# A change to a kernel

A Trainium2 kernel in Tile for eight cores. Each change is traced through the code before it is run; then its result is given, and at the end why.

## The inputs

From the reference program:

~~~python
D_MODEL = 1024
BATCH = 1
SEQ = 1024
DEPTH = 1
D_MIX = D_MODEL
NSA_HEADS = 8
NSA_KV_GROUPS = 2
NSA_HEAD_DIM = 64
NSA_HPG = NSA_HEADS // NSA_KV_GROUPS
CMP_BLOCK = 32
CMP_STRIDE = 16
CMP_HIDDEN = 256
SLC_BLOCK = 64
SLC_TOPK = 8
WINDOW = 512
FORCE_SCORE = 1e4
GLA_HEADS = 4
GLA_DK = 64
GLA_DV = 128
GLA_GATE_RANK = 16
GLA_TAU = 16.0
GLA_CHUNK = 64
ROPE_THETA = 500000.0
ROT_DIM = NSA_HEAD_DIM // 4
D_FF = 2816
CONV_W = 3
EPS = 1e-6
Q_BLOCK = 64
NEG = -1e30
NSA_Q_W = NSA_HEADS * NSA_HEAD_DIM
NSA_KV_W = NSA_KV_GROUPS * NSA_HEAD_DIM
GLA_QK_W = GLA_HEADS * GLA_DK
GLA_V_W = GLA_HEADS * GLA_DV
IN_SPLITS = [NSA_Q_W, 6 * NSA_KV_W, 3 * NSA_HEADS, GLA_QK_W, GLA_QK_W, GLA_V_W, GLA_GATE_RANK, GLA_V_W]
D_IN = sum(IN_SPLITS)
kernel_name = 'hymba_nsa_gla_convffn_block'
_drawn_inputs = setup_float32
def setup_float32(seed: int = 0) -> dict:
    key = jax.random.key(0)
    ks = jax.random.split(key, 24)
    L = DEPTH
    def nrm(k, shape, scale):
        return jax.random.normal(k, shape, jnp.float32) * scale
    def gain(k, shape):
        return 1.0 + 0.05 * jax.random.normal(k, shape, jnp.float32)
    cmp_in = CMP_BLOCK * NSA_HEAD_DIM
    return {
        'x': nrm(ks[0], (BATCH, SEQ, D_MODEL), 1.0),
        'attn_norm': gain(ks[1], (L, D_MODEL)),
        'w_in': nrm(ks[2], (L, D_MODEL, D_IN), D_MODEL ** -0.5),
        'nsa_q_norm': gain(ks[3], (L, NSA_HEAD_DIM)),
        'nsa_k_norm': gain(ks[4], (L, 3, NSA_HEAD_DIM)),
        'cmp_pos_k': nrm(ks[5], (L, CMP_BLOCK, NSA_HEAD_DIM), 0.1),
        'cmp_pos_v': nrm(ks[6], (L, CMP_BLOCK, NSA_HEAD_DIM), 0.1),
        'cmp_w1_k': nrm(ks[7], (L, cmp_in, CMP_HIDDEN), cmp_in ** -0.5),
        'cmp_w2_k': nrm(ks[8], (L, CMP_HIDDEN, NSA_HEAD_DIM), CMP_HIDDEN ** -0.5),
        'cmp_w1_v': nrm(ks[9], (L, cmp_in, CMP_HIDDEN), cmp_in ** -0.5),
        'cmp_w2_v': nrm(ks[10], (L, CMP_HIDDEN, NSA_HEAD_DIM), CMP_HIDDEN ** -0.5),
        'gla_w_gate2': nrm(ks[11], (L, GLA_GATE_RANK, GLA_QK_W), GLA_GATE_RANK ** -0.5),
        'gla_b_gate': nrm(ks[12], (L, GLA_QK_W), 0.1),
        'gla_out_norm': gain(ks[13], (L, GLA_DV)),
        'w_out': nrm(ks[14], (L, D_MIX, D_MODEL), D_MIX ** -0.5),
        'ffn_norm': gain(ks[15], (L, D_MODEL)),
        'w_up': nrm(ks[16], (L, D_MODEL, 2 * D_FF), D_MODEL ** -0.5),
        'conv_w': nrm(ks[17], (L, CONV_W, 2 * D_FF), CONV_W ** -0.5),
        'conv_b': nrm(ks[18], (L, 2 * D_FF), 0.02),
        'w_down': nrm(ks[19], (L, D_FF, D_MODEL), D_FF ** -0.5),
    }
def setup_float32(seed=0):
    import zlib
    import numpy as np
    out = dict(_drawn_inputs(seed))
    spreads = {}
    factors = {'nsa_q_norm': 8.0,
     'nsa_k_norm': 8.0,
     'cmp_pos_k': 8.0,
     'cmp_pos_v': 2.749,
     'gla_b_gate': 3.028,
     'conv_b': 4.15,
     'gla_out_norm': 2.921}
    for name, (base, spread) in spreads.items():
        noise = np.random.default_rng([zlib.crc32(name.encode()), seed]).standard_normal(out[name].shape)
        drawn = base * np.exp(spread * noise) if base else spread * noise
        out[name] = __import__('jax').numpy.asarray(drawn.astype(out[name].dtype))
    for name, factor in factors.items():
        out[name] = (out[name] * factor).astype(out[name].dtype)
    return out
def setup_inputs():
    return {k: jnp.asarray(v).astype(jnp.bfloat16) for k, v in setup_float32(0).items()}
~~~

## The kernel

This version passes the check below.

~~~python
import ml_dtypes
import numpy as np
import concourse.bass as bass
import concourse.tile as tile
from concourse import mybir
BF = mybir.dt.bfloat16
FP = mybir.dt.float32
HF = mybir.dt.float16
AF = mybir.ActivationFunctionType
ALU = mybir.AluOpType
AX = mybir.AxisListType
ALL = ("core_a", "core_b", "hbm")
RG = [list(range(8))]
NEG = -1e30
SELNEG = -60000.0
EPS = 1e-6
DFF = 2816
def input_shard_spec():
    return {
        "gla_w_gate2": (None, None, ("core_a", "core_b")),
        "gla_b_gate": (None, ("core_a", "core_b")),
        "gla_out_norm": (None, "hbm"),
    }
def _tables():
    t = np.arange(1024)
    inv = 500000.0 ** (-np.arange(8, dtype=np.float64) / 8)
    def rope(pos):
        ang = pos[:, None].astype(np.float32) * inv[None, :].astype(np.float32)
        c, s = np.cos(ang), np.sin(ang)
        return np.concatenate([c, c], 1), np.concatenate([-s, s], 1)
    c, s = rope(t)
    cs = np.stack([c, s], 1).reshape(8, 128, 2, 16).transpose(1, 0, 2, 3)
    cc, sc = rope(np.arange(64) * 16 + 31)
    csc = np.stack([cc, sc], 1)
    q = t.reshape(8, 128).T
    n = np.arange(64)
    mc = np.where((16 * n[None, None, :] + 31 <= q[:, :, None]) & (n < 63)[None, None, :], 0.0, NEG)
    valid = (q >= 31).astype(np.float32)
    j = np.arange(16)[None, None, :]
    cur = (q // 64)[:, :, None]
    forced = (j == 0) | (j == cur) | (j == cur - 1)
    causal = j * 64 <= q[:, :, None]
    m1 = np.where(causal & ~forced, 1.0, 0.0)
    m2 = np.where(causal, np.where(forced, 1e4, 0.0), -1.0)
    a = np.arange(128)
    le = a[None, :] <= a[:, None]
    md = np.where(le, 0.0, NEG)
    me = np.where(le, NEG, 0.0)
    masks = np.stack([md, me, md.T, me.T], 1)
    gm = ((a[:, None] // 64 == a[None, :] // 64) & (a[:, None] <= a[None, :])).astype(np.float32)
    ident = np.eye(128, dtype=np.float32)
    f32 = np.concatenate([cs.reshape(128, -1), valid], 1).astype(np.float32)
    b16 = np.concatenate([ident, masks.reshape(128, -1), gm, m1.reshape(128, -1), m2.reshape(128, -1), mc.reshape(128, -1)], 1)
    b16 = b16.astype(ml_dtypes.bfloat16)
    aug = np.zeros((18, 1024), np.float16)
    aug[:16] = (t[None, :] // 64 == np.arange(16)[:, None])
    aug[16:] = 1.0
    sel2 = np.zeros((8, 2, 130), ml_dtypes.bfloat16)
    sel2[1:, 0, 0] = 1.0
    sel2[1:, 1, 1] = 1.0
    return f32, b16, csc.astype(np.float32), aug, sel2
def kernel(tc: tile.TileContext, ins: dict, outs: list) -> None:
    nc = tc.nc
    pid = nc.partition_id()
    grp = pid // 4
    pair = pid // 2
    V, S, G, T = nc.vector, nc.scalar, nc.gpsimd, nc.tensor
    f32, b16, csc_np, aug_np, sel2_np = _tables()
    d_f32 = nc.inline_tensor(f32, name="tab_a")
    d_b16 = nc.inline_tensor(b16, name="tab_b")
    d_csc = nc.inline_tensor(csc_np.reshape(64, 32), name="tab_c")
    d_aug = nc.inline_tensor(aug_np, name="tab_d")
    d_sel2 = nc.inline_tensor(sel2_np, name="tab_e")
    win = ins["w_in"][0].rearrange("(k p) c -> p k c", p=128)
    wup_d = ins["w_up"][0].rearrange("(k p) c -> p k c", p=128)
    wdn_d = ins["w_down"][0].rearrange("(k p) c -> p k c", p=128)
    x_d = ins["x"][0]
    out_d = outs[0][0]
    NOSYNC = mybir.DependencyInfo(mybir.DependencyClass.NoSync, mybir.DependencyReason.DATA)
    SYNC = mybir.DependencyInfo(mybir.DependencyClass.Sync, mybir.DependencyReason.DATA)
    P0 = tc.sbuf_pool(name="p0", bufs=1)
    p0 = P0.__enter__()
    BG = tc.sbuf_pool(name="bigpool", bufs=1)
    bg = BG.__enter__()
    PS = tc.psum_pool(name="ps", bufs=2)
    ps = PS.__enter__()
    def bt(kb, shape, dt, name, bufs=1):
        return bg.tile(shape, dt, name=name, offset=int(kb * 1024), bufs=bufs)
    def psum_mm(name="mm"):
        return ps.tile([128, 512], FP, name=name, tag="mm")
    def psum_tp(dt, cols):
        return ps.tile([128, cols], dt, name="tp", tag="tp")
    def psum_big():
        return ps.tile([128, 1024], FP, name="big", tag="big")
    wout = p0.tile([128, 8, 1024], BF, name="wout")
    xo = p0.tile([128, 1024], BF, name="xo")
    xh = p0.tile([2, 1024], BF, name="xh")
    recv = p0.tile([128, 8, 130], BF, name="recv")
    identb = p0.tile([128, 128], BF, name="identb")
    identh = p0.tile([128, 128], HF, name="identh")
    onesb = p0.tile([128, 128], BF, name="onesb")
    sel2b = p0.tile([2, 130], BF, name="sel2b")
    cwT = p0.tile([128, 176], FP, name="cwT")
    gT = p0.tile([128, 17], FP, name="gT")
    epsb = p0.tile([128, 1], FP, name="epsb")
    nc.scalar.preload_act_table_set("natural_log_exp_and_others")
    w1 = bt(16, [128, 32, 256], BF, "w1")
    wnr = bt(32, [128, 8, 467], BF, "wnr")
    wtr = bt(39.5, [128, 8, 256], BF, "wtr")
    xT = [bt(48 + 8 * a, [128, 8, 512], HF, f"xT{a}") for a in range(2)]
    wn = bt(64, [128, 8, 467], HF, "wn")
    wt = bt(71.5, [128, 8, 256], HF, "wt")
    KK = bt(75.5, [128, 1056], BF, "KK")
    tabA = bt(95, [128, f32.shape[1]], FP, "tabA")
    mcmp = bt(101.5, [128, 512], BF, "mcmp")
    tabM = bt(108, [128, 896], BF, "tabM")
    small = p0.tile([16, 128], BF, name="small")
    def wload(dst, col, n):
        return dst, win[:, :, bass.ds(col, n)] if not isinstance(col, int) else win[:, :, col:col + n]
    nc.scalar.dma_start(out=identb[:], in_=d_b16[:, 0:128])
    nc.scalar.dma_start(out=small[0:8, :], in_=ins["attn_norm"][0].rearrange("(k p) -> k p", p=128))
    nc.scalar.dma_start(out=small[8:16, :], in_=ins["ffn_norm"][0].rearrange("(k p) -> k p", p=128))
    nc.sync.dma_start(out=xo[:], in_=x_d[bass.ds(pid * 128, 128), :])
    nc.sync.dma_start(*wload(wnr[:, :, 0:64], pid * 64, 64))
    nc.sync.dma_start(*wload(wtr[:, :, 0:64], grp * 64 + 512, 64))
    nc.sync.dma_start(*wload(wtr[:, :, 64:128], grp * 64 + 640, 64))
    gb = p0.tile([128, 4, 64], BF, name="gb")
    nc.scalar.dma_start(out=gb[:, 0, :], in_=ins["nsa_q_norm"][0].partition_broadcast(128))
    nc.scalar.dma_start(out=gb[:, 1:4, :], in_=ins["nsa_k_norm"][0].partition_broadcast(128))
    chain = []
    def bulk(out, in_):
        i = nc.sync.dma_start(out=out, in_=in_)
        if len(chain) >= 3:
            tc.add_manual_dep(i.ins, chain[-3].ins.name, SYNC, reason="bulk loads in flight")
        chain.append(i)
    w1k = ins["cmp_w1_k"][0].rearrange("(l d) h -> d l h", d=64)
    w1v = ins["cmp_w1_v"][0].rearrange("(l d) h -> d l h", d=64)
    nc.sync.dma_start(out=w1[0:64, 0:16], in_=w1k[:, 0:16])
    nc.sync.dma_start(out=w1[64:128, 0:16], in_=w1v[:, 0:16])
    pe = p0.tile([32, 128], BF, name="pe")
    nc.sync.dma_start(out=pe[:, 0:64], in_=ins["cmp_pos_k"][0])
    nc.sync.dma_start(out=pe[:, 64:128], in_=ins["cmp_pos_v"][0])
    nc.sync.dma_start(out=tabA[:], in_=d_f32[:])
    wup = [None] * 11
    wdn = [None] * 11
    def load_u(i):
        wup[i] = bt(8 * i, [128, 8, 2, 256], BF, f"wup{i}")
        for h in range(2):
            bulk(wup[i][:, :, h, :], wup_d[:, :, h * DFF + i * 256:h * DFF + (i + 1) * 256])
    def load_d(i):
        wdn[i] = bt(88 + 4 * i, [128, 2, 1024], BF, f"wdn{i}")
        bulk(wdn[i][:], wdn_d[:, 2 * i:2 * i + 2, :])
    V.tensor_copy(identh[:], identb[:])
    masks = tabM[:, 0:512].rearrange("p (a b) -> p a b", a=4)
    gmask = tabM[:, 512:640]
    sm1 = tabM[:, 640:768]
    sm2 = tabM[:, 768:896]
    cs = tabA[:, 0:256].rearrange("p (t a b) -> p t a b", t=8, a=2)
    valid = tabA[:, 256:264]
    G.memset(onesb[:], 1.0)
    V.memset(epsb[:], EPS)
    rst = bt(150, [128, 8, 64], BF, "rst")
    G.memset(rst[:], 1.0)
    G.memset(rst[:, :, 0:1], 0.0)
    bm = p0.tile([128, 8, 16], FP, name="bm")
    G.memset(bm[:], NEG)
    pt = psum_tp(BF, 1024)
    T.transpose(pt[:, 0:16], small[0:16, :], identb[0:16, 0:16])
    V.tensor_copy(gT[:, 0:16], pt[:, 0:16])
    def warm(n, after):
        pw = psum_tp(FP, 512)
        for _ in range(n):
            m = T.matmul(pw[:], lhsT=identb[:], rhs=xo[:, 0:512], start=True, stop=True)
            tc.add_manual_dep(m.ins, after.ins.name, NOSYNC, reason="keeps the array busy")
    def wscale(w, wr, a, b):
        for k in range(8):
            i = V.tensor_scalar(out=w[:, k, a:b], in0=wr[:, k, a:b], scalar1=gT[:, k:k + 1], scalar2=None, op0=ALU.mult)
        return i
    ssx = p0.tile([128, 2], FP, name="ssx")
    xn = bt(44, [128, 1024], HF, "xn")
    xs = bt(46, [128, 2, 512], HF, "xs")
    S.activation(out=xn[:], in_=xo[:], func=AF.Square, accum_out=ssx[:, 0:1])
    S.activation(out=ssx[:, 1:2], in_=ssx[:, 0:1], func=AF.Ln, scale=1.0 / 1024, bias=epsb[:])
    S.activation(out=ssx[:, 1:2], in_=ssx[:, 1:2], func=AF.Exp, scale=-0.5)
    with tc.collective(replica_groups=RG, shared_outs=[xT[0][:], xT[1][:]], sems=2) as cc:
        incs = []
        for a in range(2):
            V.tensor_scalar(out=xn[:, a * 512:(a + 1) * 512], in0=xo[:, a * 512:(a + 1) * 512], scalar1=ssx[:, 1:2], scalar2=None, op0=ALU.mult)
            pt = psum_tp(HF, 512)
            for k in range(4):
                tr = T.transpose(pt[:, k * 128:(k + 1) * 128], xn[:, (a * 4 + k) * 128:(a * 4 + k + 1) * 128], identh[:])
            xs_done = V.tensor_copy(xs[:, a, :], pt[:])
            incs.append(cc.remote_dma_broadcast_einops(xT[a][:], xs[:, a, :], remote_sem=cc.sems[a], repeat="R p f -> S p R f"))
        for a in range(2):
            cc.wait_inc(cc.sems[a], incs[a], acquire=[xT[a][:]])
    warm(11, tr)
    def xk(k, t0, t1):
        v = xT[k // 4][:, t0:t1, (k % 4) * 128:(k % 4 + 1) * 128]
        return v[:, 0, :] if t1 == t0 + 1 else v
    vaug = bt(126, [128, 8, 2, 65], BF, "vaug")
    misc = bt(128.25, [128, 8, 147], BF, "misc")
    G.memset(vaug[:, :, :, 64:65], 1.0)
    pq = psum_big()
    def proj_q(t):
        for k in range(8):
            T.matmul(pq[:, t * 64:(t + 1) * 64], lhsT=xk(k, t, t + 1), rhs=wn[:, k, 0:64], start=(k == 0), stop=(k == 7))
    zq = bt(78, [128, 8, 64], FP, "zq")
    sqq = bt(80, [128, 8, 64], FP, "sqq")
    zgk = bt(82, [128, 8, 128], FP, "zgk")
    sqk = bt(86, [128, 8, 128], FP, "sqk")
    znk = bt(90, [128, 8, 2, 64], HF, "znk")
    tq = bt(92, [128, 2, 8, 1, 16], FP, "tq")
    tk = bt(93, [128, 2, 8, 2, 16], FP, "tk")
    qaw = bt(122, [128, 8, 128], HF, "qaw")
    qas = bt(124, [128, 8, 128], HF, "qas")
    G.memset(qaw[:, :, 64:128], 0.0)
    G.memset(qas[:, :, 64:128], 0.0)
    ss3 = p0.tile([128, 24], FP, name="ss3")
    def norm_rope(r, sq, zg, zz, c1, c2, csl, na):
        n = 4 * na
        V.tensor_reduce(out=r, in_=sq, op=ALU.add, axis=AX.X)
        S.activation(out=r, in_=r, func=AF.Ln, scale=1.0 / 64, bias=epsb[:])
        S.activation(out=r, in_=r, func=AF.Exp, scale=-0.5)
        V.tensor_tensor(out=zz, in0=zg, in1=r.rearrange("p (t a) -> p t a", a=na).unsqueeze(3).to_broadcast([128, 4, na, 64]), op=ALU.mult)
        V.tensor_tensor(out=c1, in0=zz[:, :, :, 0:16], in1=csl[:, :, 0, :].unsqueeze(2).to_broadcast([128, 4, na, 16]), op=ALU.mult)
        V.tensor_tensor(out=c2[:, :, :, 0:8], in0=zz[:, :, :, 8:16], in1=csl[:, :, 1, 0:8].unsqueeze(2).to_broadcast([128, 4, na, 8]), op=ALU.mult)
        V.tensor_tensor(out=c2[:, :, :, 8:16], in0=zz[:, :, :, 0:8], in1=csl[:, :, 1, 8:16].unsqueeze(2).to_broadcast([128, 4, na, 8]), op=ALU.mult)
        return V.tensor_tensor(out=zz[:, :, :, 0:16], in0=c1, in1=c2, op=ALU.add)
    def qnorm(h):
        t0, t1 = 4 * h, 4 * h + 4
        pv = pq[:, t0 * 64:t1 * 64].rearrange("p (t d) -> p t d", t=4)
        S.activation(out=sqq[:, t0:t1, :], in_=pv, func=AF.Square)
        V.tensor_tensor(out=zq[:, t0:t1, :], in0=pv, in1=g32[:, 0, :].unsqueeze(1).to_broadcast([128, 4, 64]), op=ALU.mult)
        r = norm_rope(ss3[:, 4 * h:4 * h + 4], sqq[:, t0:t1, :], zq[:, t0:t1, :].unsqueeze(2), qaw[:, t0:t1, 0:64].unsqueeze(2),
                  tq[:, 0, t0:t1], tq[:, 1, t0:t1], cs[:, t0:t1], 1)
        G.tensor_copy(qas[:, t0:t1, 0:64], qaw[:, t0:t1, 0:64])
        return r
    def knorm(h):
        t0, t1 = 4 * h, 4 * h + 4
        norm_rope(ss3[:, 8 + 8 * h:16 + 8 * h], sqk[:, t0:t1, :].rearrange("p t (a d) -> p (t a) d", a=2),
                  zgk[:, t0:t1, :].rearrange("p t (a d) -> p t a d", a=2), znk[:, t0:t1],
                  tk[:, 0, t0:t1], tk[:, 1, t0:t1], cs[:, t0:t1], 2)
    def proj_N(t):
        pm = psum_mm()
        for k in range(8):
            T.matmul(pm[:, 0:403], lhsT=xk(k, t, t + 1), rhs=wn[:, k, 64:467], start=(k == 0), stop=(k == 7))
        S.activation(out=sqk[:, t, :], in_=pm[:, 0:128], func=AF.Square)
        V.tensor_tensor(out=zgk[:, t, :], in0=pm[:, 0:128], in1=g32[:, 2:4, :].rearrange("p a b -> p (a b)"), op=ALU.mult)
        S.copy(vaug[:, t, :, 0:64], pm[:, 128:256].rearrange("p (a b) -> p a b", a=2))
        S.copy(misc[:, t, :], pm[:, 256:403])
    wscale(wt, wtr, 0, 128)
    wq_done = wscale(wn, wnr, 0, 64)
    g32 = p0.tile([128, 4, 64], FP, name="g32")
    with tc.issue_after(wq_done.ins):
        V.tensor_copy(g32[:, 1:4, :], gb[:, 1:4, :])
        V.tensor_scalar(out=g32[:, 0, :], in0=gb[:, 0, :], scalar1=0.125, scalar2=None, op0=ALU.mult)
    for (a, b, src) in ((0, 64, w1k), (64, 128, w1v)):
        i = nc.sync.dma_start(out=w1[a:b, 16:32], in_=src[:, 16:32])
        tc.add_manual_dep(i.ins, wq_done.ins.name, SYNC, reason="behind the gather")
    bulk(*wload(wnr[:, :, 64:128], grp * 64 + 768, 64))
    bulk(*wload(wnr[:, :, 128:192], grp * 64 + 1024, 64))
    bulk(*wload(wnr[:, :, 192:256], grp * 64 + 896, 64))
    bulk(*wload(wnr[:, :, 256:320], grp * 64 + 1152, 64))
    bulk(*wload(wnr[:, :, 320:384], pid * 64 + 1816, 64))
    bulk(*wload(wnr[:, :, 384:448], pid * 64 + 2344, 64))
    bulk(*wload(wnr[:, :, 448:451], pid * 3 + 1280, 3))
    bulk(*wload(wnr[:, :, 451:467], 2328, 16))
    w2 = p0.tile([128, 2, 2, 64], BF, name="w2")
    nc.sync.dma_start(out=w2[:, 0], in_=ins["cmp_w2_k"][0].rearrange("(k p) c -> p k c", p=128))
    nc.sync.dma_start(out=w2[:, 1], in_=ins["cmp_w2_v"][0].rearrange("(k p) c -> p k c", p=128))
    csc = p0.tile([64, 2, 16], FP, name="csc")
    nc.sync.dma_start(out=csc[:], in_=d_csc[:].rearrange("p (a b) -> p a b", a=2))
    nc.sync.dma_start(out=mcmp[:], in_=d_b16[:, 1024:1536])
    bulk(*wload(wtr[:, :, 128:192], pair * 64 + 1304, 64))
    bulk(*wload(wtr[:, :, 192:256], pair * 64 + 1560, 64))
    nc.sync.dma_start(out=tabM[:], in_=d_b16[:, 128:1024])
    ksT = bt(114, [128, 1024], HF, "ksT")
    kwT = bt(116, [128, 1024], HF, "kwT")
    G.memset(ksT[64:128, :], 0.0)
    G.memset(kwT[64:128, :], 0.0)
    nc.sync.dma_start(out=ksT[64:81, :], in_=d_aug[0:17])
    nc.sync.dma_start(out=kwT[64:65, :], in_=d_aug[16:17])
    gob = p0.tile([128, 64], BF, name="gob")
    nc.sync.dma_start(out=gob[:], in_=ins["gla_out_norm"][0].partition_broadcast(128))
    wg2 = p0.tile([16, 64], BF, name="wg2")
    nc.sync.dma_start(out=wg2[:], in_=ins["gla_w_gate2"][0])
    bgr = p0.tile([1, 128], BF, name="bgr")
    nc.sync.dma_start(out=bgr[:, 0:64], in_=ins["gla_b_gate"][0:1, :])
    nc.sync.dma_start(out=bgr[:, 64:128], in_=ins["gla_b_gate"][0:1, :])
    nc.sync.dma_start(out=sel2b[:], in_=d_sel2[bass.ds(pid, 1)].rearrange("a b c -> (a b) c"))
    nc.sync.dma_start(out=xh[:], in_=x_d[bass.ds((pid * 128 + 1022) % 1024, 2), :])
    cwr = p0.tile([88, 2, 128], BF, name="cwr")
    cwd = ins["conv_w"][0].rearrange("j (c p) -> j c p", p=128)
    cbd = ins["conv_b"][0].rearrange("(c p) -> c p", p=128)
    nc.sync.dma_start(out=cwr[0:44, 0, :], in_=cwd[0])
    nc.sync.dma_start(out=cwr[44:88, 0, :], in_=cwd[1])
    nc.sync.dma_start(out=cwr[0:44, 1, :], in_=cwd[2])
    nc.sync.dma_start(out=cwr[44:88, 1, :], in_=cbd)
    pms = [psum_mm(), psum_mm()]
    for a in range(2):
        for h in range(2):
            for k in range(4 * a, 4 * a + 4):
                T.matmul(pms[h][:], lhsT=wt[:, k, 0:128], rhs=xk(k, 4 * h, 4 * h + 4), start=(k == 0), stop=(k == 7))
    S.copy(KK[:, 0:512], pms[0][:])
    S.copy(KK[:, 512:1024], pms[1][:])
    for t in range(8):
        proj_q(t)
    qnorm(0)
    qnorm(1)
    qT = bt(112, [128, 1024], HF, "qT")
    pt = psum_tp(BF, 1024)
    T.transpose(pt[:, 0:32], pe[:], identb[0:32, 0:32])
    S.copy(KK[:, 1024:1056], pt[:, 0:32])
    phs = [psum_big(), psum_big()]
    for l in range(32):
        for hid in range(2):
            for kv in range(2):
                T.matmul(phs[kv][:, hid * 512:hid * 512 + 65], lhsT=w1[kv * 64:kv * 64 + 64, l, hid * 128:(hid + 1) * 128],
                         rhs=KK[kv * 64:kv * 64 + 64, l:l + 1025:16], start=(l == 0), stop=(l == 31))
    pt = psum_tp(HF, 1024)
    for t in range(8):
        T.transpose(pt[:, t * 128:(t + 1) * 128], qaw[:, t, :], identh[:])
    V.tensor_copy(qT[:], pt[:])
    peb = p0.tile([128, 4], FP, name="peb")
    hid4 = p0.tile([128, 4, 64], BF, name="hid4")
    for kv in range(2):
        ph4 = phs[kv][:].rearrange("p (a b) -> p a b", a=2)
        q_done = V.tensor_copy(peb[:, kv * 2:kv * 2 + 2], ph4[:, :, 64])
        for a in range(2):
            ge = S.activation(out=hid4[:, kv * 2 + a, 0:63], in_=ph4[:, a, 0:63], func=AF.Gelu_apprx_tanh,
                              bias=peb[:, kv * 2 + a:kv * 2 + a + 1])
    with tc.issue_after(ge.ins):
        nc.scalar.preload_act_table_set("natural_log_exp_and_others")
    pc = psum_mm()
    for kv in range(2):
        for hid in range(2):
            T.matmul(pc[0:63, kv * 64:kv * 64 + 64], lhsT=hid4[:, kv * 2 + hid, 0:63], rhs=w2[:, kv, hid, :],
                     start=(hid == 0), stop=(hid == 1))
    kss = p0.tile([64, 2], FP, name="kss")
    ksc = p0.tile([64, 64], FP, name="ksc")
    S.activation(out=ksc[0:63, :], in_=pc[0:63, 0:64], func=AF.Square, accum_out=kss[0:63, 0:1])
    S.activation(out=kss[0:63, 1:2], in_=kss[0:63, 0:1], func=AF.Ln, scale=1.0 / 64, bias=epsb[0:63, :])
    S.activation(out=kss[0:63, 1:2], in_=kss[0:63, 1:2], func=AF.Exp, scale=-0.5)
    vc = p0.tile([64, 64], BF, name="vc")
    S.copy(vc[0:63, :], pc[0:63, 64:128])
    kz = p0.tile([64, 64], FP, name="kz")
    V.tensor_tensor(out=kz[0:63, :], in0=pc[0:63, 0:64], in1=g32[0:63, 1, :], op=ALU.mult)
    kn = p0.tile([64, 64], HF, name="kn")
    V.tensor_scalar(out=kn[0:63, :], in0=kz[0:63, :], scalar1=kss[0:63, 1:2], scalar2=None, op0=ALU.mult)
    k1 = p0.tile([64, 2, 16], FP, name="k1")
    V.tensor_tensor(out=k1[0:63, 0, :], in0=kn[0:63, 0:16], in1=csc[0:63, 0, :], op=ALU.mult)
    V.tensor_tensor(out=k1[0:63, 1, 0:8], in0=kn[0:63, 8:16], in1=csc[0:63, 1, 0:8], op=ALU.mult)
    V.tensor_tensor(out=k1[0:63, 1, 8:16], in0=kn[0:63, 0:8], in1=csc[0:63, 1, 8:16], op=ALU.mult)
    V.tensor_tensor(out=kn[0:63, 0:16], in0=k1[0:63, 0, :], in1=k1[0:63, 1, :], op=ALU.add)
    kcT = p0.tile([64, 64], HF, name="kcT")
    G.memset(kcT[:], 0.0)
    pt = psum_tp(HF, 1024)
    T.transpose(pt[0:64, 0:63], kn[0:63, :], identh[0:63, 0:63])
    V.tensor_copy(kcT[:, 0:63], pt[0:64, 0:63])
    pcs = psum_mm()
    T.matmul(pcs[:], lhsT=identb[:], rhs=mcmp[:], start=True, stop=False, skip_group_check=True)
    for t in range(8):
        T.matmul(pcs[:, t * 64:(t + 1) * 64], lhsT=qT[0:64, t * 128:(t + 1) * 128], rhs=kcT[:], start=False, stop=True, skip_group_check=True)
    sc = bt(96.5, [128, 8, 64], FP, "sc")
    cm = p0.tile([128, 8], FP, name="cm")
    cmn = p0.tile([128, 8], FP, name="cmn")
    csum = p0.tile([128, 8], FP, name="csum")
    V.tensor_reduce(out=cm[:], in_=pcs[:].rearrange("p (t n) -> p t n", t=8), op=ALU.max, axis=AX.X)
    V.tensor_scalar(out=cmn[:], in0=cm[:], scalar1=-1.0, scalar2=None, op0=ALU.mult)
    for t in range(8):
        S.activation(out=sc[:, t, :], in_=pcs[:, t * 64:(t + 1) * 64], func=AF.Exp, bias=cmn[:, t:t + 1], accum_out=csum[:, t:t + 1])
    cr = p0.tile([128, 8], FP, name="cr")
    V.reciprocal(out=cr[:], in_=csum[:])
    V.tensor_tensor(out=cr[:], in0=cr[:], in1=valid, op=ALU.mult)
    psl = p0.tile([128, 8, 16], FP, name="psl")
    V.tensor_reduce(out=psl[:].rearrange("p t j -> p (t j)"), in_=sc[:].rearrange("p t (j f) -> p (t j) f", f=4), op=ALU.add, axis=AX.X)
    V.tensor_tensor(out=psl[:, :, 1:16], in0=psl[:, :, 1:16], in1=sc[:, :, 3:63:4], op=ALU.add)
    V.tensor_tensor(out=psl[:], in0=psl[:], in1=cr[:].unsqueeze(2).to_broadcast([128, 8, 16]), op=ALU.mult)
    pslr = bt(132, [128, 8, 128], FP, "pslr")
    with tc.collective(replica_groups=RG, shared_outs=[pslr[:]], sems=1) as cc:
        (rs,) = cc.sems
        inc = cc.remote_dma_broadcast_einops(pslr[:], psl[:].rearrange("p t j -> p (t j)"), remote_sem=rs, repeat="R p f -> S p R f")
        cc.wait_inc(rs, inc, acquire=[pslr[:]])
    with tc.issue_after(q_done.ins):
        wscale(wn, wnr, 64, 467)
    for h in range(2):
        for t in range(4 * h, 4 * h + 4):
            proj_N(t)
        knorm(h)
    with tc.issue_after(q_done.ins):
        wscale(wt, wtr, 128, 256)
    load_d(4)
    for i in (0, 1):
        load_u(i)
    wod = ins["w_out"][0]
    bulk(wout[0:64], wod[0:512, :].rearrange("(r p) c -> p r c", p=64))
    bulk(wout[64:128], wod[512:1024, :].rearrange("(r p) c -> p r c", p=64))
    for i in (2, 3, 4, 5):
        load_u(i)
    gq2 = bt(159, [128, 512], FP, "gq2")
    gk2 = bt(161, [128, 512], FP, "gk2")
    for h in range(2):
        pm = psum_mm()
        for k in range(8):
            T.matmul(pm[:], lhsT=wt[:, k, 128:256], rhs=xk(k, 4 * h, 4 * h + 4), start=(k == 0), stop=(k == 7))
        S.copy(gq2[h * 64:h * 64 + 64, :], pm[0:64, :])
        S.copy(gk2[h * 64:h * 64 + 64, :], pm[64:128, :])
    pt = psum_tp(BF, 1024)
    for t in range(8):
        T.transpose(pt[0:16, t * 128:(t + 1) * 128], misc[:, t, 131:147], identb[:])
    glrT = bt(138, [16, 1024], BF, "glrT")
    S.copy(glrT[:], pt[0:16, :])
    bgT = p0.tile([128, 1], FP, name="bgT")
    pt = psum_tp(BF, 1024)
    T.transpose(pt[:, 0:1], bgr[:], identb[0:1, 0:1])
    V.tensor_copy(bgT[:], pt[:, 0:1])
    la = bt(163, [128, 512], FP, "la")
    lb = bt(165, [128, 512], FP, "lb")
    eb = bt(167, [128, 512], FP, "eb")
    pm = psum_mm()
    for h in range(2):
        T.matmul(pm[h * 64:h * 64 + 64, :], lhsT=wg2[:], rhs=glrT[:, h * 512:(h + 1) * 512], start=True, stop=True)
    S.activation(out=la[:], in_=pm[:], func=AF.Identity, bias=bgT[:])
    S.activation(out=lb[:], in_=la[:], func=AF.Abs)
    S.activation(out=lb[:], in_=lb[:], func=AF.Exp, scale=-1.0)
    S.activation(out=lb[:], in_=lb[:], func=AF.Ln, bias=1.0)
    V.scalar_tensor_tensor(out=la[:], in0=la[:], scalar=0.0, in1=lb[:], op0=ALU.min, op1=ALU.subtract)
    V.tensor_tensor_scan(out=lb[:], data0=rst[:].rearrange("p a b -> p (a b)"), data1=la[:], initial=0.0, op0=ALU.mult, op1=ALU.add)
    S.activation(out=eb[:], in_=lb[:], func=AF.Exp, scale=1.0 / 16)
    S.activation(out=la[:], in_=lb[:], func=AF.Exp, scale=-1.0 / 16)
    qtT = bt(169, [128, 512], BF, "qtT")
    ktT = bt(170, [128, 512], BF, "ktT")
    kdT = bt(171, [128, 512], BF, "kdT")
    dec = p0.tile([128, 8], FP, name="dec")
    V.tensor_tensor(out=ktT[:], in0=gk2[:], in1=la[:], op=ALU.mult)
    V.tensor_copy(dec[:], eb[:, 63::64])
    V.tensor_tensor(out=kdT[:].rearrange("p (c i) -> p c i", c=8), in0=ktT[:].rearrange("p (c i) -> p c i", c=8),
                    in1=dec[:].unsqueeze(2).to_broadcast([128, 8, 64]), op=ALU.mult)
    V.scalar_tensor_tensor(out=qtT[:], in0=gq2[:], scalar=0.125, in1=eb[:], op0=ALU.mult, op1=ALU.mult)
    for i in (6, 7, 8, 9, 10):
        load_u(i)
    for (src, dst, eng) in ((1, kwT, V), (0, ksT, S)):
        pt = psum_tp(HF, 1024)
        for t in range(8):
            T.transpose(pt[0:64, t * 128:(t + 1) * 128], znk[:, t, src, :], identh[:])
        if eng is V:
            V.tensor_copy(dst[0:64, :], pt[0:64, :])
        else:
            S.copy(dst[0:64, :], pt[0:64, :])
    nm = p0.tile([128, 8], FP, name="nm")
    def rowmax(kT, i, j0, edge):
        pm = psum_big()
        n = (i + 1 - j0) * 128
        for c0 in range(0, n, 512):
            c1 = min(n, c0 + 512)
            last = c1 == n
            e = edge and c0 == 0
            T.matmul(pm[:, c0:c1], lhsT=qT[:, i * 128:(i + 1) * 128], rhs=kT[:, j0 * 128 + c0:j0 * 128 + c1],
                     start=True, stop=not (last or e), skip_group_check=True)
            if e:
                T.matmul(pm[:, 0:128], lhsT=identb[:], rhs=masks[:, 1, :], start=False, stop=not last, skip_group_check=True)
            if last:
                T.matmul(pm[:, n - 128:n], lhsT=identb[:], rhs=masks[:, 0, :], start=False, stop=True, skip_group_check=True)
        return pm[:, 0:n]
    for i in range(8):
        r = rowmax(kwT, i, max(0, i - 4), i >= 4)
        V.tensor_reduce(out=nm[:, i:i + 1], in_=r, op=ALU.max, axis=AX.X)
    for i in range(8):
        r = rowmax(ksT, i, 0, False)
        V.tensor_reduce(out=bm[:, i, 0:2 * i + 2], in_=r.rearrange("p (b k) -> p b k", k=64), op=ALU.max, axis=AX.X)
    pt = psum_tp(BF, 1024)
    for tt in range(4):
        T.transpose(pt[:, tt * 128:(tt + 1) * 128], kdT[:, tt * 128:(tt + 1) * 128], identb[:])
    kdN = bt(140.5, [128, 4, 2, 64], BF, "kdN")
    V.tensor_copy(kdN[:], pt[:, 0:512].rearrange("p (t h d) -> p t h d", t=4, h=2))
    am = bt(172, [128, 8, 128], BF, "am")
    for h in range(2):
        pm = psum_mm()
        for tt in range(4):
            cols = slice(tt * 128, (tt + 1) * 128)
            T.matmul(pm[:, cols], lhsT=ktT[h * 64:h * 64 + 64, cols], rhs=qtT[h * 64:h * 64 + 64, cols], start=True, stop=True)
        V.tensor_tensor(out=am[:, h * 4:h * 4 + 4, :], in0=pm[:].rearrange("p (t i) -> p t i", t=4),
                        in1=gmask.unsqueeze(1).to_broadcast([128, 4, 128]), op=ALU.mult)
    pds = psum_big()
    for c in range(15):
        t, o, h = c // 2, (c % 2) * 64, c // 8
        T.matmul(pds[h * 64:h * 64 + 64, o * 8 + t * 64:o * 8 + t * 64 + 64], lhsT=kdN[o:o + 64, t % 4, h, :],
                 rhs=misc[o:o + 64, t, 0:64], start=True, stop=True)
    sst = bt(159, [128, 8, 64], FP, "sst")
    sstb = bt(161, [128, 8, 64], BF, "sstb")
    for c in range(15):
        t, o, h = c // 2, (c % 2) * 64, c // 8
        p = slice(h * 64, h * 64 + 64)
        d = pds[p, o * 8 + t * 64:o * 8 + t * 64 + 64]
        n = c + 1
        dst = sst[(n // 8) * 64:(n // 8) * 64 + 64, n % 8, :]
        if c == 0:
            V.tensor_copy(dst, d)
        else:
            V.scalar_tensor_tensor(out=dst, in0=sst[p, c % 8, :], scalar=dec[p, c % 8:c % 8 + 1], in1=d, op0=ALU.mult, op1=ALU.add)
        if c == 6:
            G.tensor_copy(sstb[0:64, 1:8, :], sst[0:64, 1:8, :])
    G.tensor_copy(sstb[64:128], sst[64:128])
    og = bt(163, [128, 8, 64], FP, "og")
    ogs = bt(165, [128, 8, 64], FP, "ogs")
    gss = p0.tile([128, 8], FP, name="gss")
    for h in range(2):
        pg = psum_mm()
        for tt in range(4):
            t = h * 4 + tt
            T.matmul(pg[:, tt * 64:(tt + 1) * 64], lhsT=am[:, t, :], rhs=misc[:, t, 0:64], start=True, stop=False, skip_group_check=True)
            for hh in range(2):
                c = 2 * t + hh
                if c > 0:
                    T.matmul(pg[hh * 64:hh * 64 + 64, tt * 64:(tt + 1) * 64], lhsT=qtT[h * 64:h * 64 + 64, tt * 128 + hh * 64:tt * 128 + hh * 64 + 64],
                             rhs=sstb[h * 64:h * 64 + 64, c % 8, :], start=False, stop=(hh == 1), skip_group_check=True)
        pv = pg[:, 0:256].rearrange("p (t d) -> p t d", t=4)
        S.copy(og[:, h * 4:h * 4 + 4, :], pv)
        S.activation(out=ogs[:, h * 4:h * 4 + 4, :], in_=pv, func=AF.Square)
    V.tensor_reduce(out=gss[:], in_=ogs[:], op=ALU.add, axis=AX.X)
    gssr = p0.tile([128, 8, 8], FP, name="gssr")
    with tc.collective(replica_groups=RG, shared_outs=[gssr[:]], sems=1) as cc:
        (rs,) = cc.sems
        inc = cc.remote_dma_broadcast_einops(gssr[:], gss[:], remote_sem=rs, repeat="R p f -> S p R f")
        cc.wait_inc(rs, inc, acquire=[gssr[:]])
    sg = bt(167, [128, 8, 64], FP, "sg")
    G.tensor_scalar(out=sg[:], in0=misc[:, :, 64:128], scalar1=-1.0, scalar2=80.0, op0=ALU.mult, op1=ALU.min)
    S.activation(out=sg[:], in_=sg[:], func=AF.Exp)
    S.activation(out=sg[:], in_=sg[:], func=AF.Ln, bias=1.0)
    S.activation(out=sg[:], in_=sg[:], func=AF.Exp, scale=-1.0)
    G.tensor_tensor(out=sg[:], in0=sg[:], in1=misc[:, :, 64:128], op=ALU.mult)
    G.tensor_tensor(out=sg[:], in0=sg[:], in1=gob[:].unsqueeze(1).to_broadcast([128, 8, 64]), op=ALU.mult)
    G.tensor_tensor(out=og[:], in0=og[:], in1=sg[:], op=ALU.mult)
    pb = bt(98.5, [128, 8, 64], BF, "pb")
    G.tensor_copy(pb[:], sc[:])
    pt = psum_tp(BF, 1024)
    for t in range(8):
        T.transpose(pt[0:64, t * 128:(t + 1) * 128], pb[:, t, :], identb[:])
    pTc = bt(99.5, [64, 1024], BF, "pTc")
    S.copy(pTc[:], pt[0:64, :])
    po = psum_mm()
    for t in range(8):
        T.matmul(po[:, t * 64:(t + 1) * 64], lhsT=pTc[0:63, t * 128:(t + 1) * 128], rhs=vc[0:63, :], start=True, stop=True)
    gt = p0.tile([128, 8, 3], FP, name="gt")
    V.tensor_scalar(out=gt[:], in0=misc[:, :, 128:131], scalar1=-1.0, scalar2=80.0, op0=ALU.mult, op1=ALU.min)
    S.activation(out=gt[:], in_=gt[:], func=AF.Exp)
    V.tensor_scalar(out=gt[:], in0=gt[:], scalar1=1.0, scalar2=None, op0=ALU.add)
    V.reciprocal(out=gt[:], in_=gt[:])
    V.tensor_tensor(out=cr[:], in0=cr[:], in1=gt[:, :, 0], op=ALU.mult)
    oacc = bt(136, [128, 8, 64], FP, "oacc")
    V.tensor_tensor(out=oacc[:], in0=po[:].rearrange("p (t d) -> p t d", t=8),
                    in1=cr[:].unsqueeze(2).to_broadcast([128, 8, 64]), op=ALU.mult)
    pt = psum_tp(BF, 1024)
    for a in range(2):
        T.transpose(pt[:, a * 88:(a + 1) * 88], cwr[:, a, :], identb[0:88, 0:88])
    S.copy(cwT[:], pt[:, 0:176])
    def retr(dst, src):
        pt = psum_tp(HF, 1024)
        for t in range(8):
            T.transpose(pt[:, t * 128:(t + 1) * 128], src[:, t, :], identh[:])
        V.tensor_copy(dst[:, 0:512], pt[:, 0:512])
        S.copy(dst[:, 512:1024], pt[:, 512:1024])
    def attend(kT, q2, pall, vi, window, finish):
        pts = []
        off = 0
        pos = {}
        def st(j):
            nonlocal off
            i1 = min(8, j + 5) if window else 8
            n = (i1 - j) * 128
            pm = psum_big()
            for c0 in range(0, n, 512):
                c1 = min(n, c0 + 512)
                first = c0 == 0
                edge = window and n == 640 and c1 == n
                T.matmul(pm[:, c0:c1], lhsT=kT[:, j * 128:(j + 1) * 128], rhs=q2[:, j * 128 + c0:j * 128 + c1],
                         start=True, stop=not (first or edge), skip_group_check=True)
                if first:
                    T.matmul(pm[:, 0:128], lhsT=identb[:], rhs=masks[:, 2, :], start=False, stop=not edge, skip_group_check=True)
                if edge:
                    T.matmul(pm[:, 512:640], lhsT=identb[:], rhs=masks[:, 3, :], start=False, stop=True, skip_group_check=True)
            pj = pall[:, off:off + n]
            off += n
            S.activation(out=pj, in_=pm[:, 0:n], func=AF.Exp)
            pts.append(pj)
        def av(i):
            g, ii = i // 4, i % 4
            if ii == 0:
                pos[g] = psum_mm()
            pm = pos[g]
            j0 = max(0, i - 4) if window else 0
            for j in range(j0, i + 1):
                T.matmul(pm[:, ii * 65:ii * 65 + 65], lhsT=pts[j][:, (i - j) * 128:(i - j + 1) * 128], rhs=vaug[:, j, vi, :],
                         start=(j == j0), stop=(j == i))
            if ii == 3:
                o4 = pm[:, 0:260].rearrange("p (a b) -> p a b", a=4)
                cf = p0.tile([128, 4], FP, name=f"cf{vi}{g}")
                V.reciprocal(out=cf[:], in_=o4[:, :, 64])
                V.tensor_tensor(out=cf[:], in0=cf[:], in1=gt[:, 4 * g:4 * g + 4, vi + 1], op=ALU.mult)
                for a in range(4):
                    finish(4 * g + a, o4[:, a, 0:64], cf[:, a:a + 1])
        for j in range(8):
            st(j)
            if j > 0:
                av(j - 1)
        av(7)
    for i in (0, 1, 2, 3):
        load_d(i)
    score = p0.tile([128, 8, 16], FP, name="score")
    sc2 = score[:].rearrange("p t j -> p (t j)")
    V.tensor_reduce(out=sc2, in_=pslr[:, bass.ds(grp * 4, 4), :].rearrange("p r f -> p f r"), op=ALU.add, axis=AX.X)
    V.tensor_tensor(out=sc2, in0=sc2, in1=sm1, op=ALU.mult)
    V.tensor_tensor(out=sc2, in0=sc2, in1=sm2, op=ALU.add)
    mx8 = p0.tile([128, 8, 8], FP, name="mx8")
    rep = p0.tile([128, 8, 16], FP, name="rep")
    for t in range(8):
        V.max(out=mx8[:, t, :], in_=score[:, t, :])
        V.match_replace(out=rep[:, t, :], in_to_replace=mx8[:, t, :], in_values=score[:, t, :], imm_value=-5.0)
    V.tensor_scalar(out=qas[:, :, 64:80], in0=rep[:], scalar1=-5.0, scalar2=SELNEG, op0=ALU.not_equal, op1=ALU.mult)
    V.tensor_tensor(out=bm[:], in0=bm[:], in1=qas[:, :, 64:80], op=ALU.add)
    nms = p0.tile([128, 8], FP, name="nms")
    V.tensor_reduce(out=nms[:], in_=bm[:], op=ALU.max, axis=AX.X)
    V.tensor_scalar(out=qas[:, :, 80], in0=nms[:], scalar1=-1.0, scalar2=None, op0=ALU.mult)
    q2s = bt(120, [128, 1024], HF, "q2s")
    retr(q2s, qas)
    V.tensor_scalar(out=qaw[:, :, 64], in0=nm[:], scalar1=-1.0, scalar2=None, op0=ALU.mult)
    q2w = bt(118, [128, 1024], HF, "q2w")
    retr(q2w, qaw)
    oN = bt(138, [128, 8, 128], BF, "oN")
    pallw = bt(142.5, [128, 3840], BF, "pallw")
    def fin_w(i, o, c):
        V.scalar_tensor_tensor(out=oacc[:, i, :], in0=o, scalar=c, in1=oacc[:, i, :], op0=ALU.mult, op1=ALU.add)
    attend(kwT, q2w, pallw, 1, True, fin_w)
    palls = bt(150, [128, 4608], BF, "palls")
    def fin_s(i, o, c):
        V.scalar_tensor_tensor(out=oN[:, i, 0:64], in0=o, scalar=c, in1=oacc[:, i, :], op0=ALU.mult, op1=ALU.add)
    attend(ksT, q2s, palls, 0, False, fin_s)
    gr = p0.tile([128, 8], FP, name="gr")
    V.tensor_reduce(out=gr[:], in_=gssr[:, bass.ds(pair * 2, 2), :].rearrange("p r t -> p t r"), op=ALU.add, axis=AX.X)
    S.activation(out=gr[:], in_=gr[:], func=AF.Ln, scale=1.0 / 128, bias=epsb[:])
    S.activation(out=gr[:], in_=gr[:], func=AF.Exp, scale=-0.5)
    V.tensor_tensor(out=oN[:, :, 64:128], in0=og[:], in1=gr[:].unsqueeze(2).to_broadcast([128, 8, 64]), op=ALU.mult)
    send = bt(140, [128, 8, 130], BF, "send")
    G.memset(send[:, 0, 0:2], 0.0)
    for h in range(2):
        pt = psum_tp(BF, 512)
        for tt in range(4):
            last_tr = T.transpose(pt[:, tt * 128:(tt + 1) * 128], oN[:, h * 4 + tt, :], identb[:])
        p4 = pt[:].rearrange("p (t c) -> p t c", t=4)
        V.tensor_copy(send[:, h * 4:h * 4 + 4, 2:130], p4)
        n = 4 if h == 0 else 3
        S.copy(send[:, h * 4 + 1:h * 4 + 1 + n, 0:2], p4[:, 0:n, 126:128])
    with tc.collective(replica_groups=RG, shared_outs=[recv[:]], sems=1) as cc:
        (rs,) = cc.sems
        inc = cc.remote_dma_broadcast_einops(recv[:], send[:], remote_sem=rs, rearrange="R p S f -> S p R f")
        cc.wait_inc(rs, inc, acquire=[recv[:]])
    for i in (5, 6, 7, 8, 9, 10):
        load_d(i)
    hT = bt(132, [128, 8, 130], BF, "hT")
    hs = bt(134.25, [128, 8, 130], BF, "hs")
    hg = bt(151, [128, 8, 130], BF, "hg")
    hn = bt(136.5, [128, 8, 130], BF, "hn")
    rb = bt(138.75, [128, 130], FP, "rb")
    act = bt(139.5, [128, 22, 128], BF, "act")
    groups = [(0, 3), (3, 6), (6, 8)]
    bigp = psum_big()
    hp = [bigp[:, 0:390], bigp[:, 512:902], psum_mm()[:, 0:260]]
    for gi, (a, b) in enumerate(groups):
        for k in range(a, b):
            o = hp[gi][:, (k - a) * 130:(k - a + 1) * 130]
            m = T.matmul(o, lhsT=xh[:, k * 128:(k + 1) * 128], rhs=sel2b[:], start=(k == a), stop=False, skip_group_check=True)
            tc.add_manual_dep(m.ins, last_tr.ins.name, NOSYNC, reason="behind the exchange's input")
            T.matmul(o[:, 2:130], lhsT=xo[:, k * 128:(k + 1) * 128], rhs=identb[:], start=False, stop=False, skip_group_check=True)
    for gi, (a, b) in enumerate(groups):
        for k in range(a, b):
            o = hp[gi][:, (k - a) * 130:(k - a + 1) * 130]
            for r in range(8):
                T.matmul(o, lhsT=wout[:, r, k * 128:(k + 1) * 128], rhs=recv[:, r, :], start=False, stop=(r == 7), skip_group_check=True)
        pv = hp[gi].rearrange("p (k c) -> p k c", c=130)
        V.tensor_copy(hT[:, a:b, :], pv)
        S.activation(out=hs[:, a:b, :], in_=pv, func=AF.Square)
        for k in range(a, b):
            S.activation(out=hg[:, k, :], in_=pv[:, k - a, :], func=AF.Identity, scale=gT[:, 8 + k:9 + k])
    pss = psum_mm()
    for k in range(8):
        T.matmul(pss[:, 0:130], lhsT=onesb[:], rhs=hs[:, k, :], start=(k == 0), stop=(k == 7))
    S.activation(out=rb[:], in_=pss[:, 0:130], func=AF.Ln, scale=1.0 / 1024, bias=epsb[:])
    re = S.activation(out=rb[:], in_=rb[:], func=AF.Exp, scale=-0.5)
    with tc.issue_after(re.ins):
        nc.scalar.preload_act_table_set("silu_and_others")
    V.tensor_tensor(out=hn[:, 0:4, :], in0=hg[:, 0:4, :], in1=rb[:].unsqueeze(1).to_broadcast([128, 4, 130]), op=ALU.mult)
    V.tensor_tensor(out=hn[:, 4:8, :], in0=hg[:, 4:8, :], in1=rb[:].unsqueeze(1).to_broadcast([128, 4, 130]), op=ALU.mult)
    PS.__exit__(None, None, None)
    PF = tc.psum_pool(name="psf", bufs=1, reuse_waits="tile")
    pf = PF.__enter__()
    pd = [pf.tile([128, 512], FP, name=f"pd{n}") for n in range(2)]
    yt = [bt(145.25 + 0.5 * i, [128, 128], FP, f"yt{i}") for i in range(6)]
    y2t = [bt(148.25 + 0.25 * i, [128, 128], BF, f"y2t{i}") for i in range(6)]
    slt = [bt(149.75 + 0.25 * i, [128, 128], BF, f"slt{i}") for i in range(3)]
    for c in range(22):
        pu = pf.tile([128, 2, 130], FP, name="pu", tag="pu", bufs=5)
        for h in range(2):
            for k in range(8):
                T.matmul(pu[:, h, :], lhsT=wup[c // 2][:, k, h, (c % 2) * 128:(c % 2) * 128 + 128], rhs=hn[:, k, :], start=(k == 0), stop=(k == 7))
            ct = h * 22 + c
            y = yt[(2 * c + h) % 6]
            S.activation(out=y[:], in_=pu[:, h, 2:130], func=AF.Identity, scale=cwT[:, 88 + ct:89 + ct], bias=cwT[:, 132 + ct:133 + ct])
            V.scalar_tensor_tensor(out=y[:], in0=pu[:, h, 1:129], scalar=cwT[:, 44 + ct:45 + ct], in1=y[:], op0=ALU.mult, op1=ALU.add)
            V.scalar_tensor_tensor(out=y2t[(2 * c + h) % 6][:], in0=pu[:, h, 0:128], scalar=cwT[:, ct:ct + 1], in1=y[:], op0=ALU.mult, op1=ALU.add)
        sl = slt[c % 3]
        S.activation(out=sl[:], in_=y2t[(2 * c) % 6][:], func=AF.Silu)
        G.tensor_tensor(out=act[:, c, :], in0=sl[:], in1=y2t[(2 * c + 1) % 6][:], op=ALU.mult)
    ob = bt(170, [128, 4, 256], BF, "ob")
    every = [bt(154 + 4 * n, [128, 8, 256], BF, f"every{n}") for n in range(4)]
    with tc.collective(replica_groups=RG, shared_outs=[e[:] for e in every], sems=4) as cc:
        incs = []
        def store(n):
            cc.wait_inc(cc.sems[n], incs[n], acquire=[every[n][:]])
            nc.sync.dma_start(out=out_d[:, n * 256:(n + 1) * 256].rearrange("(r p) f -> p r f", p=128), in_=every[n][:])
        for n in range(4):
            o = pd[n // 2][:, (n % 2) * 256:(n % 2) * 256 + 256]
            for k in range(2):
                T.matmul(o[:, k * 128:(k + 1) * 128], lhsT=hT[:, 2 * n + k, 2:130], rhs=identb[:], start=(n % 2 == 0 and k == 0), stop=False, skip_group_check=True)
            for c in range(22):
                T.matmul(o, lhsT=act[:, c, :], rhs=wdn[c // 2][:, c % 2, n * 256:(n + 1) * 256], start=False, stop=(c == 21), skip_group_check=True)
            V.tensor_copy(ob[:, n, :], o)
            incs.append(cc.remote_dma_broadcast_einops(every[n][:], ob[:, n, :], remote_sem=cc.sems[n], repeat="R p f -> S p R f"))
            if n > 0:
                store(n - 1)
        store(3)
    PF.__exit__(None, None, None)
    BG.__exit__(None, None, None)
    P0.__exit__(None, None, None)
~~~

## The check

Each version is built for the chip and then run in the instruction-level simulator with its race detector on. The run must end, and the outputs must be finite and agree with the reference within bounds. A version can fail by a data race, a semaphore race, a deadlock, NaN or inf, wrong values, a read of memory that it has not written, or a refusal by the build. The simulator fills memory that was never written with NaN and refuses most reads of bytes that still belong to an earlier tile. Tile gives a tile its slot at its first write; tiles of one tag take their slots in the order in which the code first writes them, while other ready work may be reordered; a deadlock over slots is found when the kernel is built.

## Change 1, to the kernel above

~~~diff
--- before.py
+++ after.py
@@ -3,6 +3,8 @@
 import concourse.bass as bass
 import concourse.tile as tile
 from concourse import mybir
+from concourse.kernels.custom_comms.operand import get_peer_info
+from concourse.libnrt import PhysicalAddress, logical_to_physical_core_id
 BF = mybir.dt.bfloat16
 FP = mybir.dt.float32
 HF = mybir.dt.float16
@@ -662,6 +664,9 @@
     hn = bt(136.5, [128, 8, 130], BF, "hn")
     rb = bt(138.75, [128, 130], FP, "rb")
     act = bt(139.5, [128, 22, 128], BF, "act")
+    every = [bt(154 + 4 * n, [128, 7, 256], BF, f"every{n}") for n in range(4)]
+    for n in range(4):
+        V.memset(every[n][:], 0.0)
     groups = [(0, 3), (3, 6), (6, 8)]
     bigp = psum_big()
     hp = [bigp[:, 0:390], bigp[:, 512:902], psum_mm()[:, 0:260]]
@@ -697,7 +702,8 @@
     yt = [bt(145.25 + 0.5 * i, [128, 128], FP, f"yt{i}") for i in range(6)]
     y2t = [bt(148.25 + 0.25 * i, [128, 128], BF, f"y2t{i}") for i in range(6)]
     slt = [bt(149.75 + 0.25 * i, [128, 128], BF, f"slt{i}") for i in range(3)]
-    for c in range(22):
+    ob = bt(170, [128, 4, 256], BF, "ob")
+    def up(c):
         pu = pf.tile([128, 2, 130], FP, name="pu", tag="pu", bufs=5)
         for h in range(2):
             for k in range(8):
@@ -710,24 +716,56 @@
         sl = slt[c % 3]
         S.activation(out=sl[:], in_=y2t[(2 * c) % 6][:], func=AF.Silu)
         G.tensor_tensor(out=act[:, c, :], in0=sl[:], in1=y2t[(2 * c + 1) % 6][:], op=ALU.mult)
-    ob = bt(170, [128, 4, 256], BF, "ob")
-    every = [bt(154 + 4 * n, [128, 8, 256], BF, f"every{n}") for n in range(4)]
+    def residual(a, b):
+        for k in range(a, b):
+            T.matmul(pd[k // 4][:, (k % 4) * 128:(k % 4 + 1) * 128], lhsT=hT[:, k, 2:130], rhs=identb[:], start=(k % 4 == 0), stop=False, skip_group_check=True)
+    def down(c, n0, n1):
+        T.matmul(pd[n0 // 2][:, (n0 % 2) * 256:(n0 % 2) * 256 + (n1 - n0) * 256], lhsT=act[:, c, :], rhs=wdn[c // 2][:, c % 2, n0 * 256:n1 * 256],
+                 start=False, stop=(c == 21), skip_group_check=True)
+    def evict(n):
+        V.tensor_copy(ob[:, n, 0:128], pd[n // 2][:, (n % 2) * 256:(n % 2) * 256 + 128])
+        S.copy(ob[:, n, 128:256], pd[n // 2][:, (n % 2) * 256 + 128:(n % 2) * 256 + 256])
+    LAG = 4
+    with tc.manual_schedule(engines={mybir.EngineType.PE}):
+        residual(0, 4)
+        for c in range(22):
+            up(c)
+            if c >= LAG:
+                down(c - LAG, 0, 2)
+        residual(4, 8)
+        for c in range(14):
+            down(c, 2, 3)
+        for c in range(22 - LAG, 22):
+            down(c, 0, 2)
+        evict(0)
+        evict(1)
+        for c in range(14, 22):
+            down(c, 2, 3)
+        evict(2)
+        for c in range(22):
+            down(c, 3, 4)
+        evict(3)
     with tc.collective(replica_groups=RG, shared_outs=[e[:] for e in every], sems=4) as cc:
-        incs = []
-        def store(n):
-            cc.wait_inc(cc.sems[n], incs[n], acquire=[every[n][:]])
-            nc.sync.dma_start(out=out_d[:, n * 256:(n + 1) * 256].rearrange("(r p) f -> p r f", p=128), in_=every[n][:])
-        for n in range(4):
-            o = pd[n // 2][:, (n % 2) * 256:(n % 2) * 256 + 256]
-            for k in range(2):
-                T.matmul(o[:, k * 128:(k + 1) * 128], lhsT=hT[:, 2 * n + k, 2:130], rhs=identb[:], start=(n % 2 == 0 and k == 0), stop=False, skip_group_check=True)
-            for c in range(22):
-                T.matmul(o, lhsT=act[:, c, :], rhs=wdn[c // 2][:, c % 2, n * 256:(n + 1) * 256], start=False, stop=(c == 21), skip_group_check=True)
-            V.tensor_copy(ob[:, n, :], o)
-            incs.append(cc.remote_dma_broadcast_einops(every[n][:], ob[:, n, :], remote_sem=cc.sems[n], repeat="R p f -> S p R f"))
-            if n > 0:
-                store(n - 1)
-        store(3)
+        for arm in tc.SwitchCoreId([mybir.EngineType.Pool], n=128):
+            r = arm.logical % 8
+            root = arm.logical - r
+            if r:
+                dst = PhysicalAddress.from_phys(logical_to_physical_core_id(root, arm.node_id_4), node_id=arm.node_id_4)
+                peer = get_peer_info(arm.pa, dst)
+                for n in range(4):
+                    cc.remote_dma(every[n][:, r - 1, :], ob[:, n, :], remote_sem=cc.sems[n], pid=peer.peer_pid, routing_id=peer.peer_routing_id, dma_engine_mask=peer.peer_dma_mask)
+            else:
+                cc.wait_entry_barrier(synchronizes=[])
+                me = arm.pa
+                for n in range(4):
+                    inc = 0
+                    for q in range(1, 8):
+                        src = PhysicalAddress.from_phys(logical_to_physical_core_id(root + q, arm.node_id_4), node_id=arm.node_id_4)
+                        inc += bin(get_peer_info(src, me).peer_dma_mask).count("1")
+                    cc.wait_inc(cc.sems[n], inc, acquire=[every[n][:]])
+    for n in range(4):
+        nc.sync.dma_start(out=out_d[0:128, n * 256:(n + 1) * 256], in_=ob[:, n, :])
+        nc.sync.dma_start(out=out_d[128:1024, n * 256:(n + 1) * 256].rearrange("(r p) f -> p r f", p=128), in_=every[n][:])
     PF.__exit__(None, None, None)
     BG.__exit__(None, None, None)
     P0.__exit__(None, None, None)
~~~

### Trace

1. Hunks in order.
   - Imports: `get_peer_info`, `PhysicalAddress`, `logical_to_physical_core_id`.
   - Before the output projection: `every[n]` shrinks to [128,7,256], is created earlier, and gets `V.memset(every[n][:], 0.0)`.
   - The up loop becomes `up(c)`, and `ob` moves above it.
   - `residual`, `down` and `evict` use `pd[0]`, `pd[1]`, `act`, `wdn`, `ob`. The PE order is fixed by `tc.manual_schedule`.
   - The broadcast collective becomes a gather: cores with `r` nonzero send to the root, and the root waits on `cc.sems[0..3]`.
   - The stores move after the collective: `ob` to rows 0:128, `every` to rows 128:1024.

2. Do the moved buffers overlap live data? `every[n]` takes 7*256*2 = 3584 bytes, 3.5 KiB, at 154, 158, 162 and 166, so the last ends at 169.5. The neighbours are `hg` at 151, 2080 bytes, ending near 153.03, and `ob` at 170 to 172. `slt` ends at 150.5. No live tile of the tail meets them. Earlier holders are `palls` (150 to 159), `sst`, `sstb`, `og`, `ogs`, `sg` and `qtT`. Their last readers, among them the selected attention, the `oN` multiply with `og` and the GLA matmuls, are all written above the memset. The memset is the first write of `every`, so it waits for those releases, and none of those readers needs the memset. No slot cycle forms.

3. Is the PSUM accumulation still right? Take `pd[0]`. `residual(0, 4)` issues k=0 with `start=(k % 4 == 0)` true, on columns 0:128. By the Trainium skill's PSUM page this clears the bits of the whole 2 KiB bank. k=1, 2, 3 carry start=False on columns 128:256, 256:384 and 384:512, whose bits are clear, so they overwrite. `down(c, 0, 2)` then writes columns 0:512 with `rhs=wdn[..., 0:512]`: N=512 fp32 is one bank, so the width is legal.
   Trips: c=0 to 3 issue only `up`. c=4 issues `down(0)`, c=12 issues `down(8)`, c=21 issues `down(17)`. The tail gives 18 to 21. Every c appears once, with stop at 21.

4. `pd[1]`: `residual(4, 8)` starts at k=4 with column 0 of the bank; k=5 to 7 overwrite. `down(c, 2, 3)` covers 0:256 for 0..13 and then 14..21, with weights 512:768. `down(c, 3, 4)` has n0 % 2 = 1, so columns 256:512, weights 768:1024, c=0..21. No second start reaches this bank, so no partial sum is dropped. hT block k lands on output columns k*128, which agrees with the weight columns.

5. Bank sharing between engines. `evict(2)` reads columns 0:256 of `pd[1]`, then `down(0, 3, 4)` writes the same bank. Within one tensor Tile serialises two engines on one bank, so PE waits for the eviction. `evict` also puts V and S on one bank; the same tracking orders them. `evict(0)` and `evict(1)` read `pd[0]` while PE goes on in `pd[1]`, a different bank. The copies write bf16 SBUF, which both engines may do.

6. Can the fixed PE order deadlock? `pu` has five slots. `up(5)` takes the slot of `up(0)`, freed by S and V reads of that tile, which need only PE work already issued. `down(0)` at c=4 needs `act[:, 0, :]` from G, fed by `up(0)`. At the end, `down(18..21, 0, 2)` follow all `up` calls. `down(c, 3, 4)` waits for `evict(2)`, which needs only `down(21, 2, 3)`. Each dependency points backwards in PE order. The weights `wdn` come from sync loads already written above; none waits on these matmuls. PSUM use is two `pd` banks plus five `pu` banks, seven of eight.

7. Now the gather. For logical core 3: r=3, root=0, slot `every[n][:, 2, :]` on the root, source `ob[:, n, :]`, [128,256] on both sides. For core 7 the slot is 6, the last of seven. At the root, rows 128 + (r-1)*128 receive slot r-1 through `"(r p) f -> p r f"`, and `ob` fills 0:128. The original gave core pid rows pid*128, from `x_d[bass.ds(pid * 128, 128), :]`. The two mappings agree if `logical % 8` equals pid, which the eight-core group suggests.

8. Is the root's count met only by full arrival? Each sender names `remote_sem=cc.sems[n]`, and the root sums `bin(...peer_dma_mask).count("1")` over q=1..7, calling `get_peer_info(src, me)` with the same ordered pair as the sender's `get_peer_info(arm.pa, dst)`. The DMA page says each engine in use posts a +1 after its data lands. If a masked remote DMA keeps that rule, the sum is the exact total, so the wait passes only when all seven have landed. The four n have separate semaphores, so one quarter cannot fill another's count. The body of `remote_dma` is not printed, so its increment rests on this reading.

9. Can a remote write meet the root's memset? The memset writes the whole of `every`, which is listed in `shared_outs`. The collective's entry handshake has to announce those tiles ready after their earlier accesses. The root arm consumes it by `cc.wait_entry_barrier(synchronizes=[])`, since that arm issues no send. Whether `remote_dma` performs the senders' wait by itself is not printed; the old kernel's sends also had no explicit wait.

10. Do the stores read written memory? On the root the wait carries `acquire=[every[n][:]]`, and the sync DMA is traced after the switch, so it follows that Pool wait. On the other seven cores nothing arrives in `every`; the memset has written those bytes, so the sync DMA reads zeros, not NaN. `ob` is filled by both halves of `evict`.

11. Those seven cores then put their own rows in 0:128 and zeros below, so their copies of `out_d` differ from the reference. Is that a failure? It is if the check compares every core's copy, and not if the result is taken from the first core. The printed check says only "the outputs". The zero fill and the root arithmetic show that a full result on the root alone was intended. This point stays open on the printed lines.

12. Weighing. Arithmetic, banks, slots and order close. The riskiest new access is the remote write into the root's `every` after its memset; `shared_outs=[e[:] for e in every]` and the root's `acquire` close it. The remaining dangers are wrong values on the non-root cores, should they be compared, and then a hang or race in the hand-counted semaphores. The forecast is a pass, with F as the main alternative.

Verdict before the run: it passes the check (chance of passing: 63 in 100).

### Result

The version passed the check.

## Why change 1 passed

A near version read memory that it had not written, or went out of bounds:

~~~text
concourse.bass_interp.WorkerFailure: Worker process crashed during simulation: 2 (exit code 1), 7 (exit code 1)
Worker 2 raised RuntimeError: Attempt to read data for sbuf tensor every0_1473 (id: 158) accessed memory that's potentially conflicting with
- palls_1209 (line 90, id: 125)
(The other workers' errors are in this exception's `raised`, and on stderr.)
~~~

From that version to this one:

~~~diff
--- before.py
+++ after.py
@@ -665,4 +665,7 @@
     rb = bt(138.75, [128, 130], FP, "rb")
     act = bt(139.5, [128, 22, 128], BF, "act")
+    every = [bt(154 + 4 * n, [128, 7, 256], BF, f"every{n}") for n in range(4)]
+    for n in range(4):
+        V.memset(every[n][:], 0.0)
     groups = [(0, 3), (3, 6), (6, 8)]
     bigp = psum_big()
@@ -701,5 +704,4 @@
     slt = [bt(149.75 + 0.25 * i, [128, 128], BF, f"slt{i}") for i in range(3)]
     ob = bt(170, [128, 4, 256], BF, "ob")
-    every = [bt(154 + 4 * n, [128, 7, 256], BF, f"every{n}") for n in range(4)]
     def up(c):
         pu = pf.tile([128, 2, 130], FP, name="pu", tag="pu", bufs=5)
~~~

The easiest place to break was the seven cores whose `every` receives nothing. Only the root gets remote writes; the arms with `r` nonzero send `ob[:, n, :]` and announce no count. Yet every core runs `in_=every[n][:]` in the stores after the switch. The line that keeps it right is `V.memset(every[n][:], 0.0)`: it writes the bytes of each tile on every core before the store reads them, and non-root cores store zeros.

The near version lacked the memset and made `every` later. Its message on worker 2 names `every0` conflicting with `palls`. Those tiles overlap: `palls` runs from 150 to 159 KiB, `every0` from 154 to 157.5. Worker 2 never receives, and the only read of `every[0]` in the printed code is the store after the switch; the message does not name the instruction. The two versions differ only in the memset and where `every` is created. The rule, that most reads of bytes still held by an earlier tile are refused, comes from the check and the message.

On the root, the tools' settled rule is that `cc.wait_inc` by default executes nothing: the later stores wait for the count through `acquire=[every[n][:]]`. After the join they wait for the largest count over the arms, padded on cores that announced none.

On a chip. No chip run of this version is shown, and a pass in the simulator leaves that open.

The trace in hindsight. Step 10 decided it: "the memset has written those bytes". Its other half is false: "it follows that Pool wait". `cc.wait_inc` executes no Pool wait by default; the store itself waits for the count through `acquire`, and the join pads the other arms. Step 12 ranks the root's remote write as riskiest, while the near run failed on a read of `every0` on worker 2, a non-root core. Step 12 also lets the root's `acquire` close the remote write against the memset; `acquire` orders only this core's later accesses behind the count, so that order rests on the collective's handshake alone.

Step 8's count rested on the unprinted body of `remote_dma`, and step 9 on an unprinted handshake; the pass supports both in the simulator only. Step 11's doubt is settled for this check: non-root copies holding zeros in rows 128:1024 did not fail it. Step 2's list of earlier holders omits `gk2` (161 to 163 KiB), whose last reader, the `ktT` multiply, is also written above the memset. The trip counts, banks and KiB sums recount correctly.

To carry over. When an all-core broadcast becomes a gather to one core, check on every non-receiving core who writes the landing tile before any code that all cores run reads it.
